# A change to a kernel

A Trainium2 kernel in Tile for eight cores. Each change is traced through the code before it is run; then its result is given, and at the end why.

## The inputs

From the reference program:

~~~python
D_MODEL = 1024
BATCH = 1
SEQ = 1024
DEPTH = 2
CTX_LEN = 256
GRID_W = 64
D_RWKV = D_MODEL // 2
RWKV_HEAD = 64
N_RWKV_HEADS = D_RWKV // RWKV_HEAD
LORA_W = 64
LORA_A = 64
LORA_G = 128
N_DIR = 2
RWKV_COLS = 3 * D_RWKV + N_DIR * LORA_W + N_DIR * LORA_A + LORA_G
N_MLA_HEADS = 8
QK_NOPE = 64
QK_ROPE = 32
QK_DIM = QK_NOPE + QK_ROPE
V_HEAD = 64
Q_LORA = 384
KV_LORA = 256
MLA_COLS = Q_LORA + KV_LORA + QK_ROPE
IN_COLS = RWKV_COLS + MLA_COLS
D_MIX = D_RWKV + N_MLA_HEADS * V_HEAD
D_FF = 2816
CONV_W = 3
Q_BLOCK = 128
ROPE_BASE = 10000.0
DEEPNORM_ALPHA = (2 * DEPTH) ** 0.25
DEEPNORM_BETA = (8 * DEPTH) ** -0.25
LN_EPS = 1e-5
RMS_EPS = 1e-6
GN_EPS = 64e-5
kernel_name = "hymba_rwkv7_mla_convffn_deepnorm_dit"
F32 = jnp.float32
~~~

The reference program's inputs, by name, type and shape, before any split over the cores:

~~~text
x: bfloat16 [1, 1024, 1024]
c: bfloat16 [1, 1024]
ctx: bfloat16 [1, 256, 1024]
c_ctx: bfloat16 [1024]
w_ada: bfloat16 [2, 1024, 6144]
b_ada: bfloat16 [2, 6144]
w_in: bfloat16 [2, 1024, 2592]
rwkv_conv: bfloat16 [2, 3, 1920]
w0: bfloat16 [2, 2, 512]
w_b: bfloat16 [2, 2, 64, 512]
a0: bfloat16 [2, 2, 512]
a_b: bfloat16 [2, 2, 64, 512]
g_b: bfloat16 [2, 128, 512]
k_k: bfloat16 [2, 512]
k_a: bfloat16 [2, 512]
r_k: bfloat16 [2, 8, 64]
gn_g: bfloat16 [2, 512]
gn_b: bfloat16 [2, 512]
q_norm_g: bfloat16 [2, 384]
w_uq: bfloat16 [2, 384, 768]
kv_norm_g: bfloat16 [2, 256]
w_ukv: bfloat16 [2, 256, 1024]
w_o: bfloat16 [2, 1024, 1024]
ln1_g: bfloat16 [2, 1024]
ln1_b: bfloat16 [2, 1024]
w_up: bfloat16 [2, 1024, 5632]
ffn_conv_w: bfloat16 [2, 3, 5632]
ffn_conv_b: bfloat16 [2, 5632]
w_down: bfloat16 [2, 2816, 1024]
ln2_g: bfloat16 [2, 1024]
ln2_b: bfloat16 [2, 1024]
~~~

## The kernel

This version passes the check below. Parts that the changes do not touch are left out, as marked.

~~~python
import math
from contextlib import ExitStack
import ml_dtypes
import numpy as np
import concourse.bass as bass
from concourse import mybir
dt = mybir.dt
ALU = mybir.AluOpType
AF = mybir.ActivationFunctionType
AX = mybir.AxisListType
F32, FR, BF, FH = dt.float32, dt.float32r, dt.bfloat16, dt.float16
GRP = [list(range(8))]
T = 168
# ... lines 14 to 17 left out
WUB = 3
# ... lines 19 to 48 left out
def edge_table():
    e = np.ones((8, 8), np.float32)
    e[0, [0, 1, 4, 5]] = 0.0
    e[7, [2, 3, 6, 7]] = 0.0
    return e
def kernel(tc, ins, outs, dump=None):
    nc = tc.nc
    V, A, PE, GP, SY = nc.vector, nc.scalar, nc.tensor, nc.gpsimd, nc.sync
    es = ExitStack()
    perm = es.enter_context(tc.sbuf_pool(name="perm", bufs=1))
    psum = es.enter_context(tc.psum_pool(name="psum", bufs=1))
    pid = nc.partition_id()
    def ps(tag="mm", bufs=6):
        return psum.tile([128, 512], F32, name="ps_" + tag, tag=tag, bufs=bufs)
    def rr(gens, filler=None, k=0):
# ... lines 64 to 72 left out
    def bc(ap, n):
        return ap.unsqueeze(1).broadcast_to([ap.shape[0], n, ap.shape[1]])
    evn = [0]
    def evac(out, in_):
        evn[0] += 1
        if evn[0] % 2:
            A.copy(out=out, in_=in_)
        else:
            V.tensor_copy(out=out, in_=in_)
    cst = perm.tile([128, 15 * 128], BF, name="cst")
    ct = nc.inline_tensor(const_table(), name="cst_table")
    A.dma_start(out=cst[:, 0:128], in_=ct[:, 0:128])
    csl = [cst[:, i * 128:(i + 1) * 128] for i in range(15)]
    maskT = [cst[:, 128:384], cst[:, 384:640]]
    maskD = [csl[5], csl[6]]
    maskN = {1 << i: csl[7 + i] for i in range(7)}
    identB = csl[0]
    identR = perm.tile([128, 128], FR, name="identR")
    blkR = perm.tile([128, 128], FR, name="blkR")
    onesR = perm.tile([128, 128], FR, name="onesR")
    onesB = perm.tile([128, 128], BF, name="onesB")
# ... lines 94 to 101 stand in the diff
    AB = perm.tile([128, 2, 128], BF, name="AB")
    GB = perm.tile([128, 2, 64], BF, name="GB")
    RKW = perm.tile([128, 2, 64], FR, name="RKW")
    hp = perm.tile([128, 2, 6], F32, name="hp")
    wts = es.enter_context(tc.sbuf_pool(name="wts", bufs=1))
    wo = wts.tile([128, 8, 1024], BF, name="wo")
    wup = es.enter_context(tc.sbuf_pool(name="wup", bufs=WUB))
    def load_wu(l, tp, gate=None):
        wu = wup.tile([128, 8, 2, 256], BF, name="wu")
        if gate is not None:
            GP.tensor_copy(out=wu[:, :, :, 0:1], in_=gate[:, 0:16].rearrange("p (a b c) -> p a b c", a=8, b=2))
        src = ins["w_up"][l].rearrange("(k p) (s c) -> p k s c", p=128, s=2)
        for s in range(2):
            SY.dma_start(out=wu[:, :, s, :], in_=src[:, :, s, tp * 256:tp * 256 + 256])
        return wu
# ... lines 117 to 123 stand in the diff
            SY.dma_start(out=tab[64 * i:64 * i + 64, :], in_=rt[bass.ds(pid, 1), :, :].squeeze(0))
        for l in range(2):
            for d in range(2):
                SY.dma_start(out=WB[64 * d:64 * d + 64, l, 64 * d:64 * d + 64], in_=ins["w_b"][l, d])
                A.dma_start(out=AB[64 * d:64 * d + 64, l, 64 * d:64 * d + 64], in_=ins["a_b"][l, d])
            A.dma_start(out=GB[:, l, :], in_=ins["g_b"][l])
        V.tensor_copy(out=identR[:], in_=csl[0])
# ... lines 131 to 191 stand in the diff
        hi = cT[:, :, 0:2].rearrange("p k v -> p v k")
        V.tensor_copy(out=hi, in_=cf[:])
        V.tensor_tensor(out=cT[:, :, 2:4].rearrange("p k v -> p v k"), in0=cf[:], in1=hi, op=ALU.subtract)
    def ada(pool, l, wada):
        p = ps()
        pv = p[:, 0:24].rearrange("p (t v) -> p t v", v=4)
        for t in range(6):
# ... lines 199 to 205 stand in the diff
        dst = mods[:, l].rearrange("p (r t) v -> p r (t v)", r=8)
        mv = mm[:].rearrange("p t v -> p (t v)")
        with tc.collective(replica_groups=GRP, shared_outs=[dst], sems=1) as cc:
            inc = cc.remote_dma_broadcast_einops(dst, mv, remote_sem=cc.sems[0], repeat="R p c -> S p R c")
            cc.wait_inc(cc.sems[0], inc, acquire=[dst])
        V.tensor_scalar(out=mods[:, l, 8:16, :], in0=mods[:, l, 8:16, :], scalar1=1.0, scalar2=None, op0=ALU.add)
        V.tensor_scalar(out=mods[:, l, 32:40, :], in0=mods[:, l, 32:40, :], scalar1=1.0, scalar2=None, op0=ALU.add)
        V.tensor_scalar(out=modg[:, l], in0=mods[:, l, 16:24, :], scalar1=MIX, scalar2=None, op0=ALU.mult)
    WBL = [(1536, 1920), (0, 768), (768, 1536), (1920, 2592)]
    def load_w(pool, l, gate=None):
# ... lines 216 to 219 left out
        src = ins["w_in"][l].rearrange("(k p) c -> p k c", p=128)
# ... lines 221 to 230 left out
        SY.dma_start(out=wkv[:], in_=ins["w_ukv"][l].rearrange("(i p) c -> p i c", p=128))
        return w, wq, wkv, wkr
    def rope_w(w, wq, wkv, wkr):
        for i in range(3):
            GP.tensor_scalar(out=wq[:, i, :, 96:128:2], in0=wq[:, i, :, 65:96:2], scalar1=-1.0, scalar2=None, op0=ALU.mult)
            GP.tensor_copy(out=wq[:, i, :, 97:128:2], in_=wq[:, i, :, 64:96:2])
        GP.tensor_copy(out=wkr[:, :, 0:32], in_=w[:, :, 2560:2592])
        GP.tensor_scalar(out=wkr[:, :, 32:64:2], in0=w[:, :, 2561:2592:2], scalar1=-1.0, scalar2=None, op0=ALU.mult)
        GP.tensor_copy(out=wkr[:, :, 33:64:2], in_=w[:, :, 2560:2592:2])
    def load_wo(l, gate):
        GP.tensor_copy(out=wo[:, :, 0:1], in_=gate[:, 0:8].unsqueeze(2))
        for s in range(2):
            SY.dma_start(out=wo[64 * s:64 * s + 64, :, :], in_=ins["w_o"][l, 512 * s:512 * s + 512, :].rearrange("(h p) c -> p h c", p=64))
    def modulate(pool, l, scp, shp, cols, lo):
        W = cols[-1][1]
# ... lines 246 to 257 left out
        for h in range(2):
            sl = slice(4 * h, 4 * h + 4)
# ... lines 260 to 263 left out
    def rstd_of(pool, src, scale, eps, W, parts=128, nm="rs"):
        t = pool.tile([128, 512], F32, name=nm, tag="rstd", bufs=2)[0:parts, 0:W]
        A.activation(out=t, in_=src, func=AF.Ln, scale=scale, bias=epsc[0:parts, eps:eps + 1])
        A.activation(out=t, in_=t, func=AF.Exp, scale=-0.5)
        return t
    class Norm:
# ... lines 270 to 272 left out
            self.p1, self.p2 = ps("acc", 2), ps("acc", 2)
        def add(self, r, m):
            W = self.W
            A.activation(out=self.sq[:, m, 0:W], in_=r[:, m, 0:W].bitcast(F32), func=AF.Square)
            self.pend = m
        def acc(self, r, m):
            W = self.W
            PE.matmul(self.p1[:, 0:W], onesR[:], r[:, m, 0:W], start=(m == 0), stop=(m == 7))
            PE.matmul(self.p2[:, 0:W], onesR[:], self.sq[:, m, 0:W], start=(m == 0), stop=(m == 7))
        def finish(self, r, l, gi, bi):
            W, pool = self.W, self.pool
            t = lambda n: pool.tile([128, T], F32, name=n)[:, 0:W]
            mean, m2, rs = t("lnmean"), t("lnm2"), t("lnrs")
            A.mul(out=mean, in_=self.p1[:, 0:W], mul=1.0 / 1024)
            V.tensor_tensor(out=m2, in0=mean, in1=mean, op=ALU.mult)
            V.scalar_tensor_tensor(out=m2, in0=self.p2[:, 0:W], scalar=1.0 / 1024, in1=m2, op0=ALU.mult, op1=ALU.subtract)
            V.tensor_scalar(out=m2, in0=m2, scalar1=0.0, scalar2=None, op0=ALU.max)
            A.activation(out=rs, in_=m2, func=AF.Ln, bias=epsc[:, 0:1])
            A.activation(out=rs, in_=rs, func=AF.Exp, scale=-0.5)
            for h in range(4):
                sl = slice(2 * h, 2 * h + 2)
                V.tensor_tensor(out=xT[:, sl, 0:W], in0=r[:, sl, 0:W].bitcast(F32), in1=bc(mean, 2), op=ALU.subtract)
            for h in range(4):
# ... lines 296 to 306 stand in the diff
            SY.dma_start(out=wada[:, 4 * i:4 * i + 4], in_=wsrc[:, 4 * i:4 * i + 4])
        xn = pool.tile([128, 1024], BF, name="xn")
        xh = pool.tile([40, 1024], BF, name="xh")
        x0, c0 = ins["x"][0], ins["ctx"][0]
        SY.dma_start(out=xn[:], in_=x0[bass.ds(pid * 128, 128), :])
        A.dma_start(out=xh[0:2], in_=x0[bass.ds((pid * 128 + 1022) % 1024, 2), :])
        A.dma_start(out=xh[2:4], in_=x0[bass.ds((pid * 128 + 128) % 1024, 2), :])
# ... lines 314 to 319 stand in the diff
            V.memset(pcon[0:64, i:i + 1], f)
            V.memset(pcon[64:128, i:i + 1], b)
        V.memset(WB[:], 0.0)
        V.memset(AB[:], 0.0)
        V.memset(onesR[:].bitcast(F32), 1.0)
# ... lines 325 to 342 stand in the diff
        HL = l == 0
        CD = FR if l == 0 else BF
        GB_ = 5
        CI = identR[:] if l == 0 else identB
# ... lines 347 to 353 left out
        KT = headp.tile([128, 1280], FH, name="KT")
# ... lines 355 to 360 left out
        r2 = headA.tile([128, 1280], FH, name="r2")
        k2 = headA.tile([128, 1280], FH, name="k2")
        vT = headA.tile([64, 1280], FH, name="vT")
        lora = [headA.tile([128, 1280], FH, name="lora%d" % i) for i in range(3)]
        with tc.sbuf_pool(name="inp%d" % l, bufs=1) as pool:
            uh, ul = modulate(pool, l, 1, 0, cols, HL)
            Z = pool.tile([128, 15, T], FH, name="Z")
            for j in list(range(12, 15)) + list(range(12)):
                p = ps()
# ... lines 370 to 378 stand in the diff
                    SY.dma_start(out=zv[q, j][:, :, 1:167], in_=Z[64 * j:64 * j + 64, 4 * q:4 * q + 4, 1:167])
            lat = lambda t, a, b: t[a:b, 256:1280].rearrange("p (r c) -> p r c", r=8)
            ctx = lambda t, a, b: t[a:b, 0:256].rearrange("p (r c) -> p r c", r=8)
            with tc.collective(replica_groups=GRP, shared_outs=[r2[:], k2[:], vT[:]] + [x[:] for x in lora], sems=1) as cc:
                inc = 0
                for i in range(3):
                    for f, (a, b) in ((lat, (2, 130)), (ctx, (134, 166))):
                        inc += cc.remote_dma_broadcast_einops(f(lora[i], 0, 128), Z[:, 12 + i, a:b], remote_sem=cc.sems[0], repeat="R p c -> S p R c")
                for dst, q, dups in ((k2, 1, 2), (r2, 0, 2), (vT, 2, 1)):
                    for d in range(dups):
                        for f, (a, b) in ((lat, (2, 130)), (ctx, (134, 166))):
                            inc += cc.remote_dma_broadcast_einops(f(dst, 64 * d, 64 * d + 64), zsend[:, 64 * q:64 * q + 64, a:b], remote_sem=cc.sems[0], rearrange="R S p c -> S p R c")
                cc.wait_inc(cc.sems[0], inc, acquire=[r2[:], k2[:], vT[:]] + [x[:] for x in lora])
            cf = pool.tile([128, 5, T], F32, name="cqf")
            sq = pool.tile([128, 5, T], FR, name="cqsq")
            for i in range(5):
                p = ps()
                us = [uh, ul] if HL else [uh]
                for n, u in enumerate(us):
                    for k in range(8):
                        PE.matmul(p[:, 0:T], w[:, k, 1920 + i * 128:2048 + i * 128], u[:, k, :], start=(n == 0 and k == 0), stop=(n == len(us) - 1 and k == 7))
                V.tensor_copy(out=cf[:, i, :], in_=p[:, 0:T])
# ... lines 401 to 403 left out
            for (a, b, n) in ((0, 3, 384), (3, 5, 256)):
                p = ps()
                for i in range(a, b):
# ... lines 407 to 413 stand in the diff
            cs = [ch, cl] if HL else [ch]
            us = [uh, ul] if HL else [uh]
            qh = pool.tile([96, 8, T], FH, name="qh")
# ... lines 417 to 420 left out
            for h in range(8):
                p = ps()
                for n, c in enumerate(cs):
# ... lines 424 to 472 left out
                inc += rd(vsend[:], v16c[:], rearrange="R t S c -> S R t c")
                cc.wait_inc(cc.sems[0], inc, acquire=outs2)
            SY.dma_start(out=VA[:, 0:2, 64:128], in_=vsend[:].rearrange("(a b) t c -> (b t) a c", a=2))
# ... lines 476 to 489 stand in the diff
            pers = hs.enter_context(tc.sbuf_pool(name="pers%d" % l, bufs=1))
            mlap = hs.enter_context(tc.sbuf_pool(name="mla%d" % l, bufs=2))
            QRt = pers.tile([128, 10, 256], CD, name="QRt")
            Kt = pers.tile([128, 10, 128], CD, name="Kt")
            Bt = pers.tile([128, 10, 128], CD, name="Bt")
            Vn = pers.tile([128, 10, 64], CD, name="Vn")
# ... lines 496 to 501 left out
            def prep(pool, o, n):
                c0, nc_ = o // 128, n // 128
                sl, cr = slice(o, o + n), slice(c0, c0 + nc_)
                f = lambda nm, d=F32: pool.tile([128, n], d, name="%s%d" % (nm, c0))[:]
                c3 = lambda t: t.rearrange("p (c t) -> p c t", t=128)
                wl, al, gl = [t[:, sl] for t in lora]
                A.activation(out=wl, in_=wl, func=AF.Tanh)
                A.activation(out=gl, in_=gl, func=AF.Tanh, scale=0.5)
                yield
                th, tha, kk, sq = f("th"), f("tha"), f("kk"), f("sqr", FR)
                p = ps()
                PE.matmul(p[:, 0:n], WB[:, l, :], wl, start=True, stop=True)
                A.activation(out=th, in_=p[:, 0:n], func=AF.Tanh, scale=0.5, bias=hp[:, l, 0:1])
                p = ps()
# ... lines 516 to 522 stand in the diff
                PE.matmul(p[0:64, 0:n], GB[:, l, :], gl, start=True, stop=True)
                A.copy(out=gT[:, sl], in_=p[0:64, 0:n])
                p = ps()
                for i in range(nc_):
                    PE.matmul(p[:, i * 64:i * 64 + 64], vT[:, (c0 + i) * 128:(c0 + i + 1) * 128], identB[0:64, 0:64], start=True, stop=True)
                A.copy(out=Vn[:, cr, :].rearrange("p c v -> p (c v)"), in_=p[:, 0:nc_ * 64])
                L = f("L")
                for c in range(nc_):
                    s = slice(c * 128, c * 128 + 128)
                    V.tensor_tensor_scan(out=L[:, s], data0=onesB[:], data1=th[:, s], initial=0.0, op0=ALU.add, op1=ALU.add)
                yield
                p = ps()
                PE.matmul(p[:, 0:n], blkR[:], sq, start=True, stop=True)
                rec = f("rec")
                V.tensor_scalar(out=rec, in0=p[:, 0:n], scalar1=1e-24, scalar2=None, op0=ALU.max)
                V.tensor_scalar(out=cc_[:, cr], in0=c3(L)[:, :, 127], scalar1=0.5, scalar2=None, op0=ALU.mult)
                V.tensor_scalar(out=ccs[:, cr], in0=cc_[:, cr], scalar1=pcon[:, 0:1], scalar2=None, op0=ALU.mult)
# ... lines 540 to 545 stand in the diff
                A.activation(out=W1, in_=L, func=AF.Exp, scale=LWC, bias=pcon[:, 2:3])
                A.activation(out=L, in_=L, func=AF.Exp, scale=-LWC, bias=pcon[:, 3:4])
                A.activation(out=rec, in_=rec, func=AF.Exp, scale=-0.5)
                A.activation(out=th, in_=th, func=AF.Exp, scale=LWC, bias=pcon[:, 4:5])
                yield
                kd = f("kd")
                V.tensor_scalar(out=kd, in0=tha, scalar1=hp[:, l, 2:3], scalar2=hp[:, l, 3:4], op0=ALU.mult, op1=ALU.add)
                V.tensor_tensor(out=kd, in0=kd, in1=k2[:, sl], op=ALU.mult)
                V.tensor_tensor(out=kk, in0=kk, in1=rec, op=ALU.mult)
                GP.tensor_tensor(out=sq, in0=r2[:, sl], in1=kd, op=ALU.mult)
                V.tensor_tensor(out=Kt[:, cr], in0=c3(kd), in1=c3(L), op=ALU.mult)
                yield
                GP.tensor_tensor(out=QRt[:, cr, 0:128], in0=c3(kk), in1=c3(th), op=ALU.mult)
                V.scalar_tensor_tensor(out=tha, in0=tha, scalar=1.0, in1=kk, op0=ALU.add, op1=ALU.mult)
                V.scalar_tensor_tensor(out=Bt[:, cr], in0=c3(tha), scalar=-0.5, in1=c3(L), op0=ALU.mult, op1=ALU.mult)
                V.tensor_tensor(out=QRt[:, cr, 128:256], in0=c3(r2[:, sl]), in1=c3(W1), op=ALU.mult)
                yield
                p = ps()
                PE.matmul(p[0:64, 0:n], RKW[:, l, :], sq, start=True, stop=True)
                V.tensor_tensor(out=bv[:, sl], in0=p[0:64, 0:n], in1=vT[:, sl], op=ALU.mult)
                yield
            def group(pool, gi, par):
                c2 = (2 * gi, 2 * gi + 1)
                cr = slice(2 * gi, 2 * gi + 2)
                g4 = lambda n, w_, d: pool.tile([128, 4, w_], d, name=n)
                v4 = lambda p: p[:].rearrange("p (g x) -> p g x", g=4)
                fl = lambda t: t.rearrange("p g x -> p (g x)")
                W, Kn, Bn = g4("W", 128, CD), g4("Kn", 64, CD), g4("Bn", 64, CD)
                ATb, X, DD = g4("ATb", 128, BF), g4("X", 128, BF), g4("DD", 256, BF)
                E1, E2 = g4("E1", 128, CD), g4("E2", 256, CD)
# ... lines 576 to 615 stand in the diff
                        AM = pool.tile([128, 4, 128], BF, name="AM")
                        GP.tensor_tensor(out=AM[:], in0=ATb[:], in1=bc(maskN[n], 4), op=ALU.mult)
                    else:
                        AM = ATb
                    pX = ps()
                    for g in range(4):
                        PE.matmul(v4(pX)[:, g], AM[:, g], D[:, g], start=True, stop=True)
                    if not gpm:
                        V.tensor_tensor(out=X[:], in0=v4(pX), in1=bc(maskN[n], 4), op=ALU.mult)
                    else:
                        A.copy(out=X[:], in_=v4(pX))
                    yield
                    if n < 64:
                        pT, pD = ps(), ps()
                        for g in range(4):
                            PE.matmul(v4(pD)[:, g], DT[:, g], X[:, g], start=True, stop=True)
                        PE.matmul(pT[:], identB[:], fl(DT), start=True, stop=False, skip_group_check=True)
                        for g in range(4):
# ... lines 634 to 639 stand in the diff
                        for g in range(4):
                            PE.matmul(v4(pT)[:, g], X[:, g], DT[:, g], start=False, stop=(g == 3), skip_group_check=True)
                        if CD == FR:
                            DTc = DD[:].bitcast(FR)
                        else:
                            DTc = D
                        A.copy(out=DTc, in_=v4(pT))
                    yield
# ... lines 648 to 653 left out
                pv = lambda t: t[:, :, cr]
# ... lines 655 to 686 left out
            def mla():
                qsets = [(256, 1024, 10)] + ([(0, 256, 2)] if need else [])
                for (q0, nq, nk) in qsets:
# ... lines 690 to 708 left out
                    for qb in range(0, nq, nb):
                        qs_ = slice(q0 + qb, q0 + qb + nb)
                        po = ps("acc", 2)
# ... lines 712 to 730 left out
                        if q0 == 0:
                            dst, sh = mctx(64, 128), (lambda a: a.rearrange("p (r c) -> p r c", r=8))
                        else:
                            dst, sh = mixo[64:128, qb // 128:qb // 128 + nb // 128, 2:130], (lambda a: a.rearrange("p (r c) -> p r c", c=128))
# ... lines 735 to 744 left out
                            p = ps("acc", 2)
# ... lines 746 to 748 left out
            def yout(pool, c0_, n):
                N = n * 128
# ... lines 751 to 759 left out
                V.tensor_tensor(out=y, in0=p[0:64, 0:N], in1=Yi[:, c0_:c0_ + n].rearrange("p c x -> p (c x)"), op=ALU.add)
                yield
                p = ps()
                PE.matmul(p[0:64, 0:N], onesR[0:64, 0:64], y, start=True, stop=True)
                yc = pool.tile([64, 512], F32, name="yc")
                V.scalar_tensor_tensor(out=yc[:, 0:N], in0=p[0:64, 0:N], scalar=-1.0 / 64, in1=y.bitcast(F32), op0=ALU.mult, op1=ALU.add)
                A.activation(out=y, in_=yc[:, 0:N], func=AF.Square)
                yield
                p = ps()
                PE.matmul(p[0:64, 0:N], onesR[0:64, 0:64], y, start=True, stop=True)
# ... lines 770 to 776 stand in the diff
                    sh = lambda a: a.rearrange("p (r c) -> p r c", r=8)
                else:
                    dst = mixo[0:64, c0_ - 2:c0_ - 2 + n, 2:130]
                    sh = lambda a: a.rearrange("p (r c) -> p r c", c=128)
                V.scalar_tensor_tensor(out=dst, in0=sh(yc[:, 0:N]), scalar=1.0 / MIX, in1=sh(gT[:, tok]), op0=ALU.mult, op1=ALU.mult)
                yield
# ... lines 783 to 811 left out
        GP.tensor_copy(out=mixo[:, 1:8, 0:2], in_=mixo[:, 0:7, 128:130])
        GP.tensor_copy(out=mixo[:, 0:7, 130:132], in_=mixo[:, 1:8, 2:4])
# ... lines 814 to 818 left out
        W = T if need else 132
# ... lines 820 to 823 left out
        with tc.sbuf_pool(name="post%d" % l, bufs=1) as pool:
            mixT = pool.tile([128, 8, T], FH, name="mixT")
            with tc.collective(replica_groups=GRP, shared_outs=[mixT[:]], sems=1) as cc:
                inc = cc.remote_dma_broadcast_einops(mixT[:, :, 0:W], mixo[:, :, 0:W], remote_sem=cc.sems[0], rearrange="R p S c -> S p R c")
                cc.wait_inc(cc.sems[0], inc, acquire=[mixT[:]])
            r = pool.tile([128, 8, T], FR, name="res")
            nm = Norm(pool, W)
            for m in range(8):
                p = ps()
                for k in range(8):
                    PE.matmul(p[:, 0:W], wo[:, k, m * 128:(m + 1) * 128], mixT[:, k, 0:W], start=(k == 0), stop=(k == 7))
                GP.tensor_scalar(out=xT[:, m, 0:W], in0=xT[:, m, 0:W], scalar1=ALPHA, scalar2=None, op0=ALU.mult)
                for v, (a, b) in enumerate(cols):
                    V.scalar_tensor_tensor(out=r[:, m, a:b], in0=p[:, a:b], scalar=modg[:, l, m, v:v + 1], in1=xT[:, m, a:b], op0=ALU.mult, op1=ALU.add)
                nm.add(r, m)
# ... lines 839 to 845 stand in the diff
            hT = pool.tile([128, 22, T], FH, name="hT")
            if True:
                for tp in range(11):
                    wu = wus[tp]
                    for t2 in range(2):
                        t = 2 * tp + t2
                        accs = []
                        for s in range(2):
                            p = ps()
                            for k in range(8):
# ... lines 856 to 864 stand in the diff
                        V.scalar_tensor_tensor(out=th[:, 1:W - 1], in0=th[:, 1:W - 1], scalar=1.0, in1=accs[0][:, 1:W - 1], op0=ALU.add, op1=ALU.mult)
                        GP.tensor_tensor(out=hT[:, t, 1:W - 1], in0=th[:, 1:W - 1], in1=accs[1][:, 1:W - 1], op=ALU.mult)
                    if tp + WUB < 11:
                        wus.append(load_wu(l, tp + WUB))
            if need:
                curW = load_w(winp, 1)
                rope_w(*curW)
            V.memset(hT[:, :, 0:1], 0.0)
            V.memset(hT[:, :, W - 1:W], 0.0)
            nm = Norm(pool, W)
            for m in range(8):
                p = ps()
                for k in range(22):
                    PE.matmul(p[:, 0:W], wd[:, k, m * 128:(m + 1) * 128], hT[:, k, 0:W], start=(k == 0), stop=(k == 21))
                GP.tensor_scalar(out=xT[:, m, 0:W], in0=xT[:, m, 0:W], scalar1=ALPHA, scalar2=None, op0=ALU.mult)
                for v, (a, b) in enumerate(cols):
                    V.scalar_tensor_tensor(out=r[:, m, a:b], in0=p[:, a:b], scalar=mods[:, l, 40 + m, v:v + 1], in1=xT[:, m, a:b], op0=ALU.mult, op1=ALU.add)
                nm.add(r, m)
# ... lines 883 to 889 stand in the diff
        on = pool.tile([128, 1024], BF, name="on")
        allo = pool.tile([128, 8, 1024], BF, name="allo")
        xb = pool.tile([128, 8, 128], FR, name="xb")
        V.tensor_copy(out=xb[:], in_=xT[:, :, 2:130])
        for h in range(2):
# ... lines 895 to 897 left out
            evac(on[:, 512 * h:512 * h + 512], p[:])
# ... lines 899 to 901 left out
        SY.dma_start(out=outs[0][0].rearrange("(r p) c -> p r c", p=128), in_=allo[:])
    es.close()
~~~

## The check

Each version is built for the chip and then run in the instruction-level simulator with its race detector on. The run must end, and the outputs must be finite and agree with the reference within bounds. A version can fail by a data race, a semaphore race, a deadlock, NaN or inf, wrong values, a read of memory that it has not written, or a refusal by the build. The simulator fills memory that was never written with NaN and refuses most reads of bytes that still belong to an earlier tile. Tile gives a tile its slot at its first write; tiles of one tag take their slots in the order in which the code first writes them, while other ready work may be reordered; a deadlock over slots is found when the kernel is built.

## Change 1, to the kernel above

~~~diff
--- before.py
+++ after.py
@@ -94,8 +94,10 @@
     tab = perm.tile([128, T], F32, name="tab")
     edge = perm.tile([128, 8], F32, name="edge")
     xT = perm.tile([128, 8, T], F32, name="xT")
-    PA = perm.tile([128, 2, 112], F32, name="PA")
-    PF = perm.tile([128, 2, 176], F32, name="PF")
+    PA = perm.tile([128, 114], F32, name="PA")
+    PL = perm.tile([128, 64], F32, name="PL")
+    PD = perm.tile([128, 28], F32, name="PD")
+    PF = perm.tile([128, 352], F32, name="PF")
     mods = perm.tile([128, 2, 48, 2], F32, name="mods")
     modg = perm.tile([128, 2, 8, 2], F32, name="modg")
     WB = perm.tile([128, 2, 128], BF, name="WB")
@@ -117,7 +119,6 @@
     epsc = perm.tile([128, 3], F32, name="epsc")
     pcon = perm.tile([128, 5], F32, name="pcon")
     def late_consts():
-        SY.dma_start(out=edge[:], in_=nc.inline_tensor(edge_table(), name="edge_tbl")[bass.ds(pid, 1), :].broadcast_to([128, 8]))
         SY.dma_start(out=cst[:, 128:1920], in_=ct[:, 128:1920])
         rt = nc.inline_tensor(rope_table(), name="rope_tbl")
         for i in range(2):
@@ -131,61 +132,67 @@
         V.tensor_copy(out=blkR[:], in_=csl[14])
     cT = perm.tile([128, 8, 4], FH, name="cT")
     rows = lambda ap: ap.rearrange("(r p) -> r p", p=128)
-    def load_cond(pool, l):
+    col = lambda t, i: t[:, i:i + 1]
+    cv = lambda l, t, j: col(PA, 45 * l + 15 * t + j)
+    fw = lambda l, t, j: col(PF, 132 * l + 44 * t + j)
+    fb = lambda l, j: col(PF, 264 + 44 * l + j)
+    def transpose_in(dst, src, n):
+        p = ps()
+        PE.matmul(p[:, 0:n], src[0:n, :], identB[0:n, 0:n], start=True, stop=True)
+        V.tensor_copy(out=dst, in_=p[:, 0:n])
+    def load_cond(pool):
         sd = pool.tile([128, 128], BF, name="stD")
-        n = 6
-        if l == 0:
-            A.dma_start(out=sd[6:14], in_=rows(ins["c"][0]))
-            A.dma_start(out=sd[14:22], in_=rows(ins["c_ctx"]))
-            n = 22
-        A.dma_start(out=sd[0:6], in_=rows(ins["b_ada"][l]))
-        p = ps()
-        PE.matmul(p[:, 0:n], sd[0:n, :], identB[0:n, 0:n], start=True, stop=True)
-        V.tensor_copy(out=PA[:, l, 89:89 + n], in_=p[:, 0:n])
-    def load_params(pool, l):
-        sa = pool.tile([128, 128], BF, name="stA")
-        sb = pool.tile([128, 128], BF, name="stB")
-        sc = pool.tile([128, 128], BF, name="stC")
-        V.memset(sa[:], 0.0)
-        q = [SY, A]
+        A.dma_start(out=sd[12:20], in_=rows(ins["c"][0]))
+        A.dma_start(out=sd[20:28], in_=rows(ins["c_ctx"]))
+        A.dma_start(out=sd[0:12], in_=rows(ins["b_ada"][:, :].flatten()))
+        transpose_in(PD[:], sd, 28)
+    def issue_params(pool):
+        st = [pool.tile([128, 128], BF, name="st%d" % i) for i in range(5)]
+        sa, sl, sb, sb2, sc = st
+        q = [A, SY]
         def ld(dst, src, i=[0]):
             i[0] += 1
             q[i[0] % 2].dma_start(out=dst, in_=src)
-        ld(sa[0:45], rows(ins["rwkv_conv"][l].flatten()))
-        ld(sa[45:48], rows(ins["q_norm_g"][l]))
-        ld(sa[48:50], rows(ins["kv_norm_g"][l]))
+        ld(sa[0:90], rows(ins["rwkv_conv"][:, :, :].flatten()))
+        ld(sa[90:96], rows(ins["q_norm_g"][:, :].flatten()))
+        ld(sa[96:100], rows(ins["kv_norm_g"][:, :].flatten()))
+        ld(sa[100:102], rows(ins["w0"][:, :, :].flatten()))
+        ld(sa[102:104], rows(ins["a0"][:, :, :].flatten()))
+        for i, n in enumerate(("k_k", "k_a", "r_k", "gn_g", "gn_b")):
+            src = ins[n][:, :] if n != "r_k" else ins[n][:, :, :].rearrange("l h k -> l (h k)")
+            for d in range(2):
+                ld(sa[104 + 2 * i:106 + 2 * i, 64 * d:64 * d + 64], src)
         for i, n in enumerate(("ln1_g", "ln1_b", "ln2_g", "ln2_b")):
-            ld(sa[50 + 8 * i:58 + 8 * i], rows(ins[n][l]))
-        ld(sa[82:83], rows(ins["w0"][l].flatten()))
-        ld(sa[83:84], rows(ins["a0"][l].flatten()))
-        for i, n in enumerate(("k_k", "k_a", "r_k", "gn_g", "gn_b")):
-            src = ins[n][l:l + 1, :] if n != "r_k" else ins[n][l]
-            for d in range(2):
-                ld(sa[84 + i:85 + i, 64 * d:64 * d + 64], src)
-        fc = rows(ins["ffn_conv_w"][l].flatten())
+            ld(sl[16 * i:16 * i + 16], rows(ins[n][:, :].flatten()))
+        fc = rows(ins["ffn_conv_w"][:, :, :].flatten())
         ld(sb[0:128], fc[0:128])
-        ld(sc[0:4], fc[128:132])
-        ld(sc[4:48], rows(ins["ffn_conv_b"][l]))
-        p = ps()
-        PE.matmul(p[:, 0:89], sa[0:89, :], identB[0:89, 0:89], start=True, stop=True)
-        V.tensor_copy(out=PA[:, l, 0:89], in_=p[:, 0:89])
-        p = ps()
-        PE.matmul(p[:, 0:128], sb[:], identB[:], start=True, stop=True)
-        V.tensor_copy(out=PF[:, l, 0:128], in_=p[:, 0:128])
-        p = ps()
-        PE.matmul(p[:, 0:48], sc[0:48, :], identB[0:48, 0:48], start=True, stop=True)
-        V.tensor_copy(out=PF[:, l, 128:176], in_=p[:, 0:48])
-        V.tensor_scalar(out=hp[:, l, 0:2], in0=PA[:, l, 82:84], scalar1=0.5, scalar2=None, op0=ALU.mult)
-        V.tensor_scalar(out=hp[:, l, 2:3], in0=PA[:, l, 85:86], scalar1=0.5, scalar2=None, op0=ALU.mult)
-        V.tensor_scalar(out=hp[:, l, 3:4], in0=PA[:, l, 85:86], scalar1=-0.5, scalar2=1.0, op0=ALU.mult, op1=ALU.add)
-        V.tensor_copy(out=RKW[:, l, :], in_=PA[:, l, 86:87].broadcast_to([128, 64]))
-        for t in range(3):
-            V.tensor_scalar(out=PF[:, l, 44 * t + 22:44 * t + 44], in0=PF[:, l, 44 * t + 22:44 * t + 44], scalar1=0.5, scalar2=None, op0=ALU.mult)
-        V.tensor_scalar(out=PF[:, l, 154:176], in0=PF[:, l, 154:176], scalar1=0.5, scalar2=None, op0=ALU.mult)
+        ld(sb2[0:128], fc[128:256])
+        ld(sc[0:8], fc[256:264])
+        ld(sc[8:96], rows(ins["ffn_conv_b"][:, :].flatten()))
+        return st
+    def finish_params(st):
+        sa, sl, sb, sb2, sc = st
+        transpose_in(PA[:], sa, 114)
+        transpose_in(PL[:], sl, 64)
+        transpose_in(PF[:, 0:128], sb, 128)
+        transpose_in(PF[:, 128:256], sb2, 128)
+        transpose_in(PF[:, 256:352], sc, 96)
+        for l in range(2):
+            V.tensor_scalar(out=hp[:, l, 0:1], in0=col(PA, 100 + l), scalar1=0.5, scalar2=None, op0=ALU.mult)
+            V.tensor_scalar(out=hp[:, l, 1:2], in0=col(PA, 102 + l), scalar1=0.5, scalar2=None, op0=ALU.mult)
+            V.tensor_scalar(out=hp[:, l, 2:3], in0=col(PA, 106 + l), scalar1=0.5, scalar2=None, op0=ALU.mult)
+            V.tensor_scalar(out=hp[:, l, 3:4], in0=col(PA, 106 + l), scalar1=-0.5, scalar2=1.0, op0=ALU.mult, op1=ALU.add)
+            V.tensor_copy(out=RKW[:, l, :], in_=col(PA, 108 + l).broadcast_to([128, 64]))
+        for i in range(6):
+            V.tensor_scalar(out=PF[:, 44 * i + 22:44 * i + 44], in0=PF[:, 44 * i + 22:44 * i + 44], scalar1=0.5, scalar2=None, op0=ALU.mult)
+        for l in range(2):
+            V.tensor_scalar(out=PF[:, 286 + 44 * l:308 + 44 * l], in0=PF[:, 286 + 44 * l:308 + 44 * l], scalar1=0.5, scalar2=None, op0=ALU.mult)
+    def pin():
+        tc.keep_in_program_order(A.preload_act_table_set("natural_log_exp_and_others"))
     def silu_c(pool):
         cf = pool.tile([128, 2, 8], F32, name="cf")
         th = pool.tile([128, 2, 8], F32, name="cth")
-        src = PA[:, 0, 95:111].rearrange("p (v k) -> p v k", v=2)
+        src = PD[:, 12:28].rearrange("p (v k) -> p v k", v=2)
         A.activation(out=th[:], in_=src, func=AF.Tanh, scale=0.5)
         V.tensor_scalar(out=th[:], in0=th[:], scalar1=0.5, scalar2=0.5, op0=ALU.mult, op1=ALU.add)
         V.tensor_tensor(out=cf[:], in0=src, in1=th[:], op=ALU.mult)
@@ -199,7 +206,7 @@
             for k in range(8):
                 PE.matmul(pv[:, t, :], wada[:, k, t * 128:(t + 1) * 128], cT[:, k, :], start=(k == 0), stop=(k == 7))
         mm = perm.tile([128, 6, 2], F32, name="mymod%d" % l)
-        V.tensor_tensor(out=mm[:], in0=pv[:, :, 0:2], in1=PA[:, l, 89:95].unsqueeze(2).broadcast_to([128, 6, 2]), op=ALU.add)
+        V.tensor_tensor(out=mm[:], in0=pv[:, :, 0:2], in1=PD[:, 6 * l:6 * l + 6].unsqueeze(2).broadcast_to([128, 6, 2]), op=ALU.add)
         V.tensor_tensor(out=mm[:], in0=mm[:], in1=pv[:, :, 2:4], op=ALU.add)
         return mm
     def ada_gather(l, mm):
@@ -296,11 +303,11 @@
                 sl = slice(2 * h, 2 * h + 2)
                 V.tensor_tensor(out=xT[:, sl, 0:W], in0=xT[:, sl, 0:W], in1=bc(rs, 2), op=ALU.mult)
                 for k in range(2 * h, 2 * h + 2):
-                    A.activation(out=xT[:, k, 0:W], in_=xT[:, k, 0:W], func=AF.Identity, scale=PA[:, l, gi + k:gi + k + 1], bias=PA[:, l, bi + k:bi + k + 1])
+                    A.activation(out=xT[:, k, 0:W], in_=xT[:, k, 0:W], func=AF.Identity, scale=col(PL, gi + 8 * l + k), bias=col(PL, bi + 8 * l + k))
     winctx = ExitStack()
     winp = winctx.enter_context(tc.sbuf_pool(name="winp0", bufs=1))
     with tc.sbuf_pool(name="init", bufs=1) as pool:
-        load_cond(pool, 0)
+        load_cond(pool)
         wada = pool.tile([128, 8, 768], BF, name="wada")
         wsrc = ins["w_ada"][0].rearrange("(k p) c -> p k c", p=128)
         for i in range(2):
@@ -314,6 +321,7 @@
         A.dma_start(out=xh[4:6], in_=c0[bass.ds((pid * 32 + 254) % 256, 2), :])
         A.dma_start(out=xh[6:38], in_=c0[bass.ds(pid * 32, 32), :])
         A.dma_start(out=xh[38:40], in_=c0[bass.ds((pid * 32 + 32) % 256, 2), :])
+        A.dma_start(out=edge[:], in_=nc.inline_tensor(edge_table(), name="edge_tbl")[bass.ds(pid, 1), :].broadcast_to([128, 8]))
         for i, e in enumerate((1e-5, 1e-6, 64e-5)):
             V.memset(epsc[:, i:i + 1], e)
         for i, (f, b) in enumerate(((1.0, -1.0), (0.0, 1.0), (0.0, LWC), (0.0, -LWC), (-LWC, 0.0))):
@@ -325,18 +333,21 @@
         V.memset(onesB[:], 1.0)
         silu_c(pool)
         mm0 = ada(pool, 0, wada)
-        load_params(pool, 0)
+        st = issue_params(pool)
         W0 = load_w(winp, 0, mm0[:].rearrange("p t v -> p (t v)"))
-        late_consts()
-        ada_gather(0, mm0)
-        rope_w(*W0)
         for k in range(8):
             p = ps()
             PE.matmul(p[:, 0:128], xn[:, k * 128:(k + 1) * 128], identB[:], start=True, stop=True)
             PE.matmul(p[:, 128:168], xh[:, k * 128:(k + 1) * 128], identB[0:40, 0:40], start=True, stop=True)
-            evac(xT[:, k, 2:130], p[:, 0:128])
-            evac(xT[:, k, 0:2], p[:, 128:130])
-            evac(xT[:, k, 130:168], p[:, 130:168])
+            cp = V.tensor_copy if k < 5 else A.copy
+            cp(out=xT[:, k, 2:130], in_=p[:, 0:128])
+            cp(out=xT[:, k, 0:2], in_=p[:, 128:130])
+            cp(out=xT[:, k, 130:168], in_=p[:, 130:168])
+        pin()
+        ada_gather(0, mm0)
+        finish_params(st)
+        late_consts()
+        rope_w(*W0)
     curW = W0
     for l in range(2):
         need = l == 0
@@ -370,9 +381,9 @@
                 for k in range(8):
                     PE.matmul(p[:, 0:T], w[:, k, j * 128:(j + 1) * 128], uh[:, k, :], start=(k == 0), stop=(k == 7))
                 acc = pool.tile([128, T], F32, name="cacc", bufs=3)
-                A.activation(out=acc[:, 1:167], in_=p[:, 1:167], func=AF.Copy, scale=PA[:, l, 15 + j:16 + j])
-                V.scalar_tensor_tensor(out=acc[:, 1:167], in0=p[:, 0:166], scalar=PA[:, l, j:j + 1], in1=acc[:, 1:167], op0=ALU.mult, op1=ALU.add)
-                V.scalar_tensor_tensor(out=Z[:, j, 1:167], in0=p[:, 2:168], scalar=PA[:, l, 30 + j:31 + j], in1=acc[:, 1:167], op0=ALU.mult, op1=ALU.add)
+                A.activation(out=acc[:, 1:167], in_=p[:, 1:167], func=AF.Copy, scale=cv(l, 1, j))
+                V.scalar_tensor_tensor(out=acc[:, 1:167], in0=p[:, 0:166], scalar=cv(l, 0, j), in1=acc[:, 1:167], op0=ALU.mult, op1=ALU.add)
+                V.scalar_tensor_tensor(out=Z[:, j, 1:167], in0=p[:, 2:168], scalar=cv(l, 2, j), in1=acc[:, 1:167], op0=ALU.mult, op1=ALU.add)
             zv = zsend[:].rearrange("(i j) (q p) c -> q j p i c", j=2, p=64)
             for q in range(3):
                 for j in range(2):
@@ -407,7 +418,7 @@
                     PE.matmul(p[:, 0:T], onesR[:], sq[:, i, :], start=(i == a), stop=(i == b - 1))
                 rs = rstd_of(pool, p[:, 0:T], 1.0 / n, 1, T)
                 for i in range(a, b):
-                    V.scalar_tensor_tensor(out=cf[:, i, :], in0=cf[:, i, :], scalar=PA[:, l, 45 + i:46 + i], in1=rs[:, 0:T], op0=ALU.mult, op1=ALU.mult)
+                    V.scalar_tensor_tensor(out=cf[:, i, :], in0=cf[:, i, :], scalar=col(PA, 90 + 3 * l + i if i < 3 else 93 + 2 * l + i), in1=rs[:, 0:T], op0=ALU.mult, op1=ALU.mult)
                 A.copy(out=ch[:, a:b, :], in_=cf[:, a:b, :])
                 if HL:
                     V.tensor_tensor(out=cl[:, a:b, :], in0=cf[:, a:b, :], in1=ch[:, a:b, :], op=ALU.subtract)
@@ -476,14 +487,12 @@
             if need:
                 wada = pool.tile([128, 8, 768], BF, name="wada")
                 SY.dma_start(out=wada[:], in_=ins["w_ada"][1].rearrange("(k p) c -> p k c", p=128))
-                load_cond(pool, 1)
-                load_params(pool, 1)
                 ada_gather(1, ada(pool, 1, wada))
         winctx.close()
         if dump:
             dump("Z%d" % l, r2, k2, vT, lora, QT, KT, VA)
-        wus = [load_wu(l, i, r2) for i in range(WUB)]
-        load_wo(l, r2)
+        wus = [load_wu(l, i, KT) for i in range(WUB)]
+        load_wo(l, KT)
         V.memset(mixo[:], 0.0)
         mctx = lambda a, b: mixo[a:b, :, 134:166]
         with ExitStack() as hs:
@@ -516,7 +525,7 @@
                 PE.matmul(p[:, 0:n], AB[:, l, :], al, start=True, stop=True)
                 A.activation(out=tha, in_=p[:, 0:n], func=AF.Tanh, scale=0.5, bias=hp[:, l, 1:2])
                 V.tensor_scalar(out=gl, in0=gl, scalar1=0.5, scalar2=0.5, op0=ALU.mult, op1=ALU.add)
-                V.tensor_scalar(out=kk, in0=k2[:, sl], scalar1=PA[:, l, 84:85], scalar2=None, op0=ALU.mult)
+                V.tensor_scalar(out=kk, in0=k2[:, sl], scalar1=col(PA, 104 + l), scalar2=None, op0=ALU.mult)
                 A.activation(out=sq, in_=kk, func=AF.Square)
                 yield
                 p = ps()
@@ -540,6 +549,8 @@
                 V.scalar_tensor_tensor(out=c3(L), in0=c3(L), scalar=pcon[:, 0:1], in1=ccs[:, cr].unsqueeze(2).broadcast_to([128, nc_, 128]), op0=ALU.mult, op1=ALU.subtract)
                 V.scalar_tensor_tensor(out=L, in0=th, scalar=pcon[:, 1:2], in1=L, op0=ALU.mult, op1=ALU.add)
                 yield
+                if o == 0:
+                    pin()
                 W1 = f("W1")
                 V.tensor_tensor(out=th, in0=L, in1=th, op=ALU.subtract)
                 A.activation(out=rec, in_=rec, func=AF.Ln)
@@ -576,40 +587,56 @@
                 ddv = DD[:].rearrange("p g x -> p (g x)")
                 D = ddv[:, 0:512].rearrange("p (g x) -> p g x", g=4)
                 DT = ddv[:, 512:1024].rearrange("p (g x) -> p g x", g=4)
+                v2 = lambda p: p[:, 0:512].rearrange("p (c x) -> p c x", c=2)
+                pa, pd = ps(), ps()
+                for g in range(4):
+                    rows, c = slice(64 * (g // 2), 64 * (g // 2) + 64), c2[g % 2]
+                    PE.matmul(v4(pa)[:, g], Bt[rows, c, :], QRt[rows, c, 0:128], start=True, stop=True)
+                for g in range(4):
+                    rows, c = slice(64 * (g // 2), 64 * (g // 2) + 64), c2[g % 2]
+                    PE.matmul(v4(pd)[:, g], QRt[rows, c, 0:128], Bt[rows, c, :], start=True, stop=True)
                 for d in range(2):
-                    rows = slice(64 * d, 64 * d + 64)
                     gs = slice(2 * d, 2 * d + 2)
-                    p1, p3 = ps(), ps()
-                    v2 = lambda p: p[:, 0:512].rearrange("p (c x) -> p c x", c=2)
-                    v1 = lambda p: p[:, 0:256].rearrange("p (c x) -> p c x", c=2)
-                    for ci, c in enumerate(c2):
-                        PE.matmul(v2(p1)[:, ci], Bt[rows, c, :], QRt[rows, c, :], start=True, stop=True)
-                    for ci, c in enumerate(c2):
-                        PE.matmul(v1(p3)[:, ci], QRt[rows, c, 0:128], Bt[rows, c, :], start=True, stop=True)
-                    V.tensor_tensor(out=ATb[:, gs], in0=v2(p1)[:, :, 0:128], in1=bc(maskT[d][:, 0:128], 2), op=ALU.mult)
-                    V.tensor_tensor(out=D[:, gs], in0=v1(p3), in1=bc(maskD[d], 2), op=ALU.mult)
-                    V.tensor_tensor(out=E1[:, gs], in0=v2(p1)[:, :, 128:256], in1=bc(maskT[d][:, 128:256], 2), op=ALU.mult)
-                    yield
+                    V.tensor_tensor(out=ATb[:, gs], in0=v4(pa)[:, gs], in1=bc(maskT[d][:, 0:128], 2), op=ALU.mult)
+                for d in range(2):
+                    gs = slice(2 * d, 2 * d + 2)
+                    V.tensor_tensor(out=D[:, gs], in0=v4(pd)[:, gs], in1=bc(maskD[d], 2), op=ALU.mult)
+                yield
+                GP.tensor_tensor(out=DT, in0=ATb[:], in1=bc(maskN[1], 4), op=ALU.mult)
+                GP.tensor_tensor(out=DT, in0=DT, in1=bc(csl[0], 4), op=ALU.add)
                 V.tensor_tensor(out=D, in0=D, in1=bc(csl[0], 4), op=ALU.add)
-                V.tensor_tensor(out=DT, in0=ATb[:], in1=bc(maskN[1], 4), op=ALU.mult)
-                V.tensor_tensor(out=DT, in0=DT, in1=bc(csl[0], 4), op=ALU.add)
-                for d in range(2):
-                    rows = slice(64 * d, 64 * d + 64)
-                    p2 = ps()
-                    for ci, c in enumerate(c2):
-                        PE.matmul(v2(p2)[:, ci], Kt[rows, c, :], QRt[rows, c, :], start=True, stop=True)
-                    V.tensor_tensor(out=E2[:, 2 * d:2 * d + 2], in0=v2(p2), in1=bc(maskT[d], 2), op=ALU.mult)
-                    yield
-                for src, dst in ((QRt, W), (Kt, Kn), (Bt, Bn)):
-                    p = ps()
-                    for ci, c in enumerate(c2):
-                        PE.matmul(p[:, ci * 128:ci * 128 + 128], src[:, c, 0:128], CI, start=True, stop=True)
-                    A.copy(out=dst[:, :, 0:64].rearrange("p (d c) x -> p c d x", d=2), in_=p[:, 0:256].rearrange("p (c d x) -> p c d x", c=2, d=2))
-                yield
-                p = ps()
-                for g in range(4):
-                    PE.matmul(p[:, g * 64:g * 64 + 64], E2[:, g, 0:128], Vn[:, c2[g % 2], :], start=True, stop=True)
-                A.copy(out=W[:, :, 64:128], in_=p[:, 0:256].rearrange("p (g x) -> p g x", g=4))
+                yield
+                def extra(i):
+                    if i < 2:
+                        d = i
+                        rows = slice(64 * d, 64 * d + 64)
+                        p2 = ps()
+                        for ci, c in enumerate(c2):
+                            PE.matmul(v2(p2)[:, ci], Kt[rows, c, :], QRt[rows, c, :], start=True, stop=True)
+                        V.tensor_tensor(out=E2[:, 2 * d:2 * d + 2], in0=v2(p2), in1=bc(maskT[d], 2), op=ALU.mult)
+                    elif i == 2:
+                        p1 = ps()
+                        for g in range(4):
+                            rows, c = slice(64 * (g // 2), 64 * (g // 2) + 64), c2[g % 2]
+                            PE.matmul(v4(p1)[:, g], Bt[rows, c, :], QRt[rows, c, 128:256], start=True, stop=True)
+                        for d in range(2):
+                            gs = slice(2 * d, 2 * d + 2)
+                            V.tensor_tensor(out=E1[:, gs], in0=v4(p1)[:, gs], in1=bc(maskT[d][:, 128:256], 2), op=ALU.mult)
+                    elif i == 3:
+                        for src, dst in ((QRt, W), (Kt, Kn)):
+                            p = ps()
+                            for ci, c in enumerate(c2):
+                                PE.matmul(p[:, ci * 128:ci * 128 + 128], src[:, c, 0:128], CI, start=True, stop=True)
+                            A.copy(out=dst[:, :, 0:64].rearrange("p (d c) x -> p c d x", d=2), in_=p[:, 0:256].rearrange("p (c d x) -> p c d x", c=2, d=2))
+                    elif i == 4:
+                        p = ps()
+                        for ci, c in enumerate(c2):
+                            PE.matmul(p[:, ci * 128:ci * 128 + 128], Bt[:, c, 0:128], CI, start=True, stop=True)
+                        A.copy(out=Bn[:].rearrange("p (d c) x -> p c d x", d=2), in_=p[:, 0:256].rearrange("p (c d x) -> p c d x", c=2, d=2))
+                        p = ps()
+                        for g in range(4):
+                            PE.matmul(p[:, g * 64:g * 64 + 64], E2[:, g, 0:128], Vn[:, c2[g % 2], :], start=True, stop=True)
+                        A.copy(out=W[:, :, 64:128], in_=p[:, 0:256].rearrange("p (g x) -> p g x", g=4))
                 for li, n in enumerate((2, 4, 8, 16, 32, 64)):
                     gpm = n >= 8
                     if gpm:
@@ -634,6 +661,7 @@
                             PE.matmul(v4(pT)[:, g], X[:, g], DT[:, g], start=False, stop=(g == 3), skip_group_check=True)
                         V.tensor_tensor(out=D, in0=v4(pD), in1=D, op=ALU.add)
                         A.copy(out=fl(DT), in_=pT[:])
+                        extra(li)
                     else:
                         pT = ps()
                         PE.matmul(pT[:], identB[:], fl(DT), start=True, stop=False, skip_group_check=True)
@@ -770,7 +798,7 @@
                 rs = rstd_of(pool, p[0:64, 0:N], 1.0 / 64, 2, N, 64)
                 V.tensor_tensor(out=yc[:, 0:N], in0=yc[:, 0:N], in1=rs[0:64, 0:N], op=ALU.mult)
                 yield
-                A.activation(out=yc[:, 0:N], in_=yc[:, 0:N], func=AF.Identity, scale=PA[0:64, l, 87:88], bias=PA[0:64, l, 88:89])
+                A.activation(out=yc[:, 0:N], in_=yc[:, 0:N], func=AF.Identity, scale=PA[0:64, 110 + l:111 + l], bias=PA[0:64, 112 + l:113 + l])
                 V.tensor_tensor(out=yc[:, 0:N], in0=yc[:, 0:N], in1=bv[:, tok], op=ALU.add)
                 if c0_ == 0:
                     dst = mctx(0, 64)
@@ -839,7 +867,7 @@
                 if m:
                     nm.acc(r, m - 1)
             nm.acc(r, 7)
-            nm.finish(r, l, 50, 58)
+            nm.finish(r, l, 0, 16)
             if dump:
                 dump("X1%d" % l, xT)
             uh, _ = modulate(pool, l, 4, 3, cols, False)
@@ -856,9 +884,9 @@
                                 PE.matmul(p[:, 0:W], wu[:, k, s, t2 * 128:t2 * 128 + 128], uh[:, k, 0:W], start=(k == 0), stop=(k == 7))
                             j = t + 22 * s
                             acc = pool.tile([128, T], F32, name="facc%d" % s, bufs=2)
-                            A.activation(out=acc[:, 1:W - 1], in_=p[:, 1:W - 1], func=AF.Identity, scale=PF[:, l, 44 + j:45 + j], bias=PF[:, l, 132 + j:133 + j])
-                            V.scalar_tensor_tensor(out=acc[:, 1:W - 1], in0=p[:, 0:W - 2], scalar=PF[:, l, j:j + 1], in1=acc[:, 1:W - 1], op0=ALU.mult, op1=ALU.add)
-                            V.scalar_tensor_tensor(out=acc[:, 1:W - 1], in0=p[:, 2:W], scalar=PF[:, l, 88 + j:89 + j], in1=acc[:, 1:W - 1], op0=ALU.mult, op1=ALU.add)
+                            A.activation(out=acc[:, 1:W - 1], in_=p[:, 1:W - 1], func=AF.Identity, scale=fw(l, 1, j), bias=fb(l, j))
+                            V.scalar_tensor_tensor(out=acc[:, 1:W - 1], in0=p[:, 0:W - 2], scalar=fw(l, 0, j), in1=acc[:, 1:W - 1], op0=ALU.mult, op1=ALU.add)
+                            V.scalar_tensor_tensor(out=acc[:, 1:W - 1], in0=p[:, 2:W], scalar=fw(l, 2, j), in1=acc[:, 1:W - 1], op0=ALU.mult, op1=ALU.add)
                             accs.append(acc)
                         th = pool.tile([128, T], F32, name="fth", bufs=2)
                         A.activation(out=th[:, 1:W - 1], in_=accs[0][:, 1:W - 1], func=AF.Tanh, scale=0.5)
@@ -883,7 +911,8 @@
                 if m:
                     nm.acc(r, m - 1)
             nm.acc(r, 7)
-            nm.finish(r, l, 66, 74)
+            pin()
+            nm.finish(r, l, 32, 48)
         wdctx.close()
         headctx.close()
     with tc.sbuf_pool(name="fin", bufs=1) as pool:
~~~

### Trace

1. Hunks in order.
- Tiles: `PA` becomes [128,114]; `PL` [128,64] and `PD` [128,28] are new; `PF` becomes [128,352]. All are F32 in `perm`.
- `late_consts` loses the `edge` load.
- Loaders: `load_cond`, `issue_params`, `finish_params`, `transpose_in` and `pin` replace the per-layer loaders; staging is `stD` and `st0`..`st4`; PSUM tag "mm".
- `silu_c` and `ada` read `PD`.
- `Norm.finish` reads `PL`.
- Init: `edge` loads on the ScalarE queue, the transposes move up, then `pin`, `ada_gather`, `finish_params`, `late_consts`, `rope_w`.
- Convolution and norm columns go through `cv` and `col`.
- Layer-1 parameter loads are dropped; the gate of `load_wu` and `load_wo` becomes `KT`.
- `prep`: new `PA` column and a `pin`.
- `group`: PSUM tiles `pa`, `pd`, and `p1` in `extra(2)` hold both directions; `DT` moves to GpSimd; E1, E2, W, Kn, Bn move into `extra(i)`.
- `yout`, FFN and the two `finish` calls get new indices.

2. Space. The `perm` parameter tiles were 2·112·4 + 2·176·4 = 2304 bytes; they are now 456 + 256 + 112 + 1408 = 2232. `init` gains two 256-byte staging tiles. The growth is negligible.

3. Is every staged row of `sa` written now that `V.memset(sa[:], 0.0)` is gone? The convolution has 15 blocks (RWKV_COLS = 1920), times 3 taps and 2 layers: rows 0..89. The q norm takes 2·384/128 = 6 rows, 90..95; the kv norm 4 rows, 96..99. w0 and a0 take 100..103. The five 64-wide vectors take 104..113, with both column halves filled by `64 * d:64 * d + 64`. The transpose reads exactly 114 rows, so the memset is not needed.

4. Readers of `PA`. `cv(1,2,14)` is 45+30+14 = 89, the last convolution row. The q norm at l=1, i=2 is 95; the kv norm at l=0, i=3 is 96, and at l=1, i=4 is 99. k_k is 104+l, k_a 106+l, r_k 108+l, gn_g 110+l, gn_b 112+l, as `hp`, `RKW`, `kk` and `yout` use them. All agree.

5. `PL`: each name takes 16 rows, layer-major, and `gi + 8 * l + k` with 0, 16 and 32, 48 ends at 48+8+7 = 63. `PF`: 2·3·44 = 264 weight rows, split 128+128+8, then 88 bias rows; `sc` holds 8+88 = 96 and fills 256..351. `fw(1,2,43)` = 132+88+43 = 263; `fb(1,43)` = 351. The halving loop covers 44i+22..44i+43 for i = 0..5 and biases 286..307 and 330..351, the same second halves as before. `PD`: b_ada rows 0..11, c 12..19, c_ctx 20..27; `silu_c` reads 12..27. These close.

6. Init order. Do the early transposes need anything from `late_consts`? They use `identB`, which is `csl[0]`, loaded by `A.dma_start(out=cst[:, 0:128], ...)` at the start. `finish_params` uses only `identB` too. `epsc` is still written before its readers. `edge` is written under the same name. Tile orders the rest.

7. `pin()` loads a table on ScalarE. The Trainium skill (ScalarE: Activation LUTs) says that the compiler back end places a load before an activation that needs one, and that the named set has both exp and ln. An extra load changes time, not values. How the builder treats `keep_in_program_order` is not visible.

8. Gate. `gate[:, 0:16]` now reads all 128 partitions of `KT` [128,1280]. Does anything write partitions 96..127, with QK_DIM = 96 and `qh` only 96 rows? The lines that fill `KT` (424 to 472) are left out, so this stays open. The dtype, FH, equals that of `r2`, so the copies are legal, and the column read is later overwritten by the weight DMA.

9. `extra` schedule. It is called in the `n < 64` branch with li = 0..4, so i = 0, 1 write E2, i = 2 writes E1, i = 3 writes W and Kn, i = 4 writes Bn and the second half of W. The last reads E2 from i = 0, 1. All five trips finish before n = 64 and the code after the loop. Shapes: `Bn` [128,4,64] viewed as (c,d,x) from 256 columns matches.

10. PSUM slots. `pa` and `pd` are read before their `yield`; `pX`, `pT`, `pD` and the tiles of `extra` are all read before the next `yield`. No "mm" tile is held over a yield inside the changed part, so six slots give no cycle. The GpSimd operations on `DT` take `ATb`, `maskN[1]` and `csl[0]`, all SBUF, so the rule against GpSimd in PSUM is kept.

11. Matmuls in `pa`, by hand:
- g=0: `rows` = 0..63, c = 2gi, columns 0..127.
- g=1: `rows` = 0..63, c = 2gi+1, columns 128..255.
- g=2: `rows` = 64..127, columns 256..383.
- g=3: `rows` = 64..127, columns 384..511.
All write 128 output partitions of one [128,512] F32 tile, which is 2048 bytes: exactly one bank. Accumulation flags do no harm, as each is `start=True, stop=True` on its own columns and nothing accumulates later. That is not the only rule for the bank, though.

12. Are g=1 and g=2 safe next to each other on TensorE? Their contraction is 64 rows, starting at partitions 0 and 64, so they sit in different row tiles of one tiling mode. The Trainium skill (PSUM) says that different row tiles cannot access the same PSUM bank at the same time, that software must order them, and that two such writes into one bank and quadrant raise the collision error, or silently give wrong sums when very narrow. The TensorE page has matmuls on distinct row groups running concurrently, starting about 4 ns apart. Disjoint columns do not help, since the rule goes by bank and quadrant.

13. Does anything order them? Between g=1 and g=2 the code has no read and no wait. The removed code did keep them apart: in `for d in range(2)` each direction took fresh `p1, p3 = ps(), ps()`, so a bank only saw one `rows` range. The change merges both ranges into `pa`, again into `pd`, and again into `p1` of `extra(2)`. The suspicion does not close.

14. Counter-check on neighbours. `extra(0)` and `extra(1)` keep one `p2` per d, so E2 is clean. W, Kn and Bn contract over 128 rows, one tile. The init pair into `p[:, 0:128]` and `p[:, 128:168]` has 128 and 40 rows, both starting at partition 0, hence not two row tiles at 0 and 64. The fault is limited to `pa`, `pd` and `p1`, met first at the first group of layer 0.

15. Weighing. The parameter repacking is index-exact. The unseen upper rows of `KT` are a lesser, undecided risk. The row-tile pair in `pa` follows from printed lines, occurs in every group of both layers, and nothing orders the two writes. The forecast is a PSUM bank conflict between matmuls of row tiles 0 and 64.

Verdict before the run: it fails with a data race (chance of passing: 27 in 100).

### Result

The version failed with a data race.

~~~text
concourse.bass_interp.WorkerRaceCondition: Worker process crashed during simulation: 1 (exit code 1), 2 (exit code 1), 3 (exit code 1), 4 (exit code 1), 5 (exit code 1), 6 (exit code 1), 7 (exit code 1), 8 (exit code 1)
Worker 1 raised bass_rust.PsumBankConflict: PSUM bank conflict (core 0): PE WRITE(ps_mm_1571) and the earlier PE WRITE(ps_mm_1571) both use PSUM bank 2, partitions 0-31, and nothing orders them: the earlier instruction is PE instruction #1125 and engine PE is only synchronized with PE instructions through #1117. PSUM collision: two Tensor Engine matmuls from different row tiles (stationary operands at SBUF partitions 0 and 64, tiling mode 64x128) write the same PSUM bank quadrant (partitions 0-127 and 0-127) without ordering. The PE array runs different row tiles of one tiling mode concurrentl [cut]
Prior Instruction I-1574 :  PE Matmult out=[dt.float32@ps_mm_1571_set+128:[[512, 128], [1, 128]]] in=[dt.float32r@QRt_1093_set+256:[[2560, 64], [1, 128]], dt.float32r@Bt_1095_set+128:[[1280, 64], [1, 128]]] start_tensor_calc=True stop_tensor_calc=True tile_size=(64, 128) tile_position=(0, 0)  layer=timed_kernel
Current Instruction I-1575 :  PE Matmult out=[dt.float32@ps_mm_1571_set+256:[[512, 128], [1, 128]]] in=[dt.float32r@QRt_1093_set+163840:[[2560, 64], [1, 128]], dt.float32r@Bt_1095_set+81920:[[1280, 64], [1, 128]]] start_tensor_calc=True stop_tensor_calc=True tile_size=(64, 128) tile_position=(64, 0)  layer=timed_kernel
Prior Instruction Traceback:
File "kernel.py", line 829, in kernel
rr([group(pool, gi, i) for i, gi in enumerate((0, 1, 4, 2, 3))], mg, 1)
File "kernel.py", line 68, in rr
next(g)
File "kernel.py", line 594, in group
PE.matmul(v4(pa)[:, g], Bt[rows, c, :], QRt[rows, c, 0:128], start=True, stop=True)
~~~

## Trying a fix

Steps 12 and 13 found it: I-1574 is `pa` g=1 (`+128`, SBUF partition 0), I-1575 is g=2 (`+256`, partition 64), both in `ps_mm_1571`, bank 2. PE #1125 is unordered, synchronized only through #1117; the explanation is cut. `pd` and `p1` of `extra(2)` share the slip.

~~~diff
--- before.py
+++ after.py
@@ -589,17 +589,13 @@
                 DT = ddv[:, 512:1024].rearrange("p (g x) -> p g x", g=4)
                 v2 = lambda p: p[:, 0:512].rearrange("p (c x) -> p c x", c=2)
-                pa, pd = ps(), ps()
-                for g in range(4):
-                    rows, c = slice(64 * (g // 2), 64 * (g // 2) + 64), c2[g % 2]
-                    PE.matmul(v4(pa)[:, g], Bt[rows, c, :], QRt[rows, c, 0:128], start=True, stop=True)
-                for g in range(4):
-                    rows, c = slice(64 * (g // 2), 64 * (g // 2) + 64), c2[g % 2]
-                    PE.matmul(v4(pd)[:, g], QRt[rows, c, 0:128], Bt[rows, c, :], start=True, stop=True)
                 for d in range(2):
-                    gs = slice(2 * d, 2 * d + 2)
-                    V.tensor_tensor(out=ATb[:, gs], in0=v4(pa)[:, gs], in1=bc(maskT[d][:, 0:128], 2), op=ALU.mult)
-                for d in range(2):
-                    gs = slice(2 * d, 2 * d + 2)
-                    V.tensor_tensor(out=D[:, gs], in0=v4(pd)[:, gs], in1=bc(maskD[d], 2), op=ALU.mult)
+                    rows, gs = slice(64 * d, 64 * d + 64), slice(2 * d, 2 * d + 2)
+                    pa, pd = ps(), ps()
+                    for ci, c in enumerate(c2):
+                        PE.matmul(v4(pa)[:, ci], Bt[rows, c, :], QRt[rows, c, 0:128], start=True, stop=True)
+                    for ci, c in enumerate(c2):
+                        PE.matmul(v4(pd)[:, ci], QRt[rows, c, 0:128], Bt[rows, c, :], start=True, stop=True)
+                    V.tensor_tensor(out=ATb[:, gs], in0=v4(pa)[:, 0:2], in1=bc(maskT[d][:, 0:128], 2), op=ALU.mult)
+                    V.tensor_tensor(out=D[:, gs], in0=v4(pd)[:, 0:2], in1=bc(maskD[d], 2), op=ALU.mult)
                 yield
                 GP.tensor_tensor(out=DT, in0=ATb[:], in1=bc(maskN[1], 4), op=ALU.mult)
@@ -616,11 +612,10 @@
                         V.tensor_tensor(out=E2[:, 2 * d:2 * d + 2], in0=v2(p2), in1=bc(maskT[d], 2), op=ALU.mult)
                     elif i == 2:
-                        p1 = ps()
-                        for g in range(4):
-                            rows, c = slice(64 * (g // 2), 64 * (g // 2) + 64), c2[g % 2]
-                            PE.matmul(v4(p1)[:, g], Bt[rows, c, :], QRt[rows, c, 128:256], start=True, stop=True)
                         for d in range(2):
-                            gs = slice(2 * d, 2 * d + 2)
-                            V.tensor_tensor(out=E1[:, gs], in0=v4(p1)[:, gs], in1=bc(maskT[d][:, 128:256], 2), op=ALU.mult)
+                            rows, gs = slice(64 * d, 64 * d + 64), slice(2 * d, 2 * d + 2)
+                            p1 = ps()
+                            for ci, c in enumerate(c2):
+                                PE.matmul(v4(p1)[:, ci], Bt[rows, c, :], QRt[rows, c, 128:256], start=True, stop=True)
+                            V.tensor_tensor(out=E1[:, gs], in0=v4(p1)[:, 0:2], in1=bc(maskT[d][:, 128:256], 2), op=ALU.mult)
                     elif i == 3:
                         for src, dst in ((QRt, W), (Kt, Kn)):
~~~

Each live `pa`, `pd` and `p1` now receives one `rows` range, and a slot passes to the other range only after its VectorE read. At most two such tiles are open together in a group, as `p1, p3` were, and all are read before the next yield, so six slots should suffice. Masks and output slices are unchanged. The remaining risk is a fault hidden behind this early stop: the `KT` gate, the moved loads or left-out code. Chance of passing: 82 in 100.

The patched version was refused by the build.

~~~text
[INTERNAL_ERROR] [NCC_INLA001] Unhandled exception with message: === BIR verification failed ===
Reason: Instruction output is consumed by FP32r matmult I-2461 but is not rounded to FP32r
Instruction: I-1578
Opcode: TensorTensor
Instruction Source: (TensorTensor: I-1578)Source Kernel "test_kernel:timed_kernel"File "kernel.py",line 599
~~~

### A second try, on top of the first

The first cause is not contradicted: the PSUM conflict is no longer what is reported, and a different fault shows. The refusal proves no race absent. Line 599 is the patched `V.tensor_tensor(out=D[:, gs], ...)`. I-1578 is its first instance, counting on from I-1574: BF into the lower half of `DD`. At n=64 with CD == FR, `DTc = DD[:].bitcast(FR)` lays an FR view over those bytes. I-2461 is likely a left-out matmul reading `DTc`; the verifier links it to the BF write despite the FR `A.copy`. Why the starting kernel was accepted is not shown. The repair must keep `DTc` off BF-written storage. `E2[:, :, 0:128]` is FR in layer 0, has the same shape, and its printed reader, `extra(4)`, precedes n=64.

~~~diff
--- before.py
+++ after.py
@@ -664,5 +664,5 @@
                             PE.matmul(v4(pT)[:, g], X[:, g], DT[:, g], start=False, stop=(g == 3), skip_group_check=True)
                         if CD == FR:
-                            DTc = DD[:].bitcast(FR)
+                            DTc = E2[:, :, 0:128]
                         else:
                             DTc = D
~~~

`DD` then has only BF views in printed code, while every printed write to layer 0's `E2` is FR. No SBUF is added, and Tile orders the copy after the reads in `extra(4)`. Layer 1 keeps `DTc = D`. Two risks remain: a left-out line may still need the first half of `E2`, giving wrong values, or I-2461 may read something other than `DTc`. The PSUM repair also still has to pass the detector. Chance of passing: 66 in 100.

The patched version passed the check.

The run confirms the two patches together: the detector accepts split `pa`, `pd` and `p1`, the build accepts `DTc` in `E2`. It was not run on a chip. They cure the fault and give up the merged PSUM tiles.

"At most two such tiles are open together" is false: four `pa`/`pd` tiles can be, within six slots. "Must keep `DTc` off BF-written storage" is too strong: the starting kernel passed with it there. That `E2`'s first half was free was a guess.

## Why change 1 failed

The rule is the one on the Trainium skill's PSUM page: TensorE writes from different row tiles of one tiling mode into one bank and quadrant need ordering, which queue order does not give.

A chip would be harmed too: the page reports error 1004 from four fp32 columns per matmul, and these write 128 (this kernel on a chip: not run).

The second fault has its rule in the build's message: a TensorTensor output that an FP32r matmul consumes must be rounded to FP32r. `DD` takes BF writes and is then viewed as FR through `bitcast`. The same view stood in the starting kernel and was accepted, so what made the verifier pair the `D` write with that matmul is not shown. With the FR view moved to `E2` the build accepts the kernel, which fits this reading.

The trace in hindsight. The forecast rested on the real first fault. Steps 11 to 13 decided it and hold, as do the recounts: 114 rows of `sa`, 264 weight columns, 2232 bytes against 2304.

One clause of step 8 is a slip: the weight DMA overwrites the column of `wu` and `wo` that the gate copy writes, not the column read from `KT`. Step 8 left the upper rows of `KT` open; the patched version keeps the gate and passed, so it does not fail the check. On step 7's open point, the builder accepts `keep_in_program_order`; its effect is not shown.

The trace did not weigh the FR view of `DD`. The build refused it only after the first try, and no run isolates what brought that on.

To carry over. When matmuls of different row tiles (here operands of 64 rows that start at SBUF partitions 0 and 64) are merged into one PSUM tile, check that no two row tiles of one tiling mode write the same bank and quadrant unless a wait or an explicit drain separates them; a PSUM tile per row tile is the simple way. Disjoint columns and TensorE queue order are not enough.
